# Forward pass of a sequence model with SSD, attention and MLP layers

A Trainium2 kernel in raw Bass, and a series of changes to it. Each change is traced through the code, then its result is given.

`build_program` appends instructions to one queue per engine. `P.do` puts semaphore waits in front of an instruction unless that engine has already waited for as high a count, and returns a token naming the semaphore and count that the instruction raises on completion. Scratch slots come from `Ring` objects, and a slot's `free` holds the token of its last reader, which the next user must wait for. In the SSD part a loop over 8 groups of 6 `block` products feeds `conv_block` or a gate, then `ripen`, which finishes entries through `taps`, `half_tanh` and `silu_end` into one half of `G6`. A generator `ssd_core` per group is resumed once per block by `run(coros)`, so its steps interleave with the blocks of the next two groups.

## The inputs

The reference program's inputs, by name, type and shape:

~~~text
x: float32 [1, 256, 1024]
meta_tokens: float32 [16, 1024]
ln_mix: float32 [2, 1024]
ln_mlp: float32 [2, 1024]
ssd_w_in: float32 [1, 1024, 6176]
ssd_conv_w: float32 [1, 4, 4096]
ssd_conv_b: float32 [1, 4096]
ssd_dt_bias: float32 [1, 32]
ssd_a_log: float32 [1, 32]
ssd_d: float32 [1, 32]
ssd_norm: float32 [1, 2048]
ssd_w_out: float32 [1, 2048, 1024]
mla_w_in: float32 [1, 1024, 672]
mla_q_a_norm: float32 [1, 384]
mla_w_q_b: float32 [1, 384, 1536]
mla_kv_a_norm: float32 [1, 256]
mla_w_kv_b: float32 [1, 256, 2048]
mla_q_norm: float32 [1, 96]
mla_k_norm: float32 [1, 96]
mla_w_out: float32 [1, 1024, 1024]
mlp_w_up: float32 [2, 1024, 4096]
mlp_w_down: float32 [2, 4096, 1024]
mem_2: float32 [1, 256, 1024]
mem_norm_gain_2: float32 [1024]
norm_gains_2: float32 [2, 6, 1024]
ml_w_in_2: float32 [1, 1024, 3080]
ml_b_gate_2: float32 [1, 8]
ml_head_gain_2: float32 [1, 1024]
ml_w_out_2: float32 [1, 1024, 1024]
sb_w_qkv_2: float32 [1, 1024, 3072]
sb_w_out_2: float32 [1, 1024, 1024]
xa_w_q_2: float32 [2, 1024, 1024]
xa_w_kv_2: float32 [2, 1024, 2048]
xa_w_o_2: float32 [2, 1024, 1024]
ffn_w_gate_up_2: float32 [2, 1024, 5632]
ffn_w_down_2: float32 [2, 2816, 1024]
~~~

## The kernel

This version passes the check below. Parts that the changes do not touch are left out, as marked.

~~~python
from contextlib import ExitStack
import concourse.bass as bass
from concourse import mybir
ALU = mybir.AluOpType
ACT = mybir.ActivationFunctionType
AX = mybir.AxisListType
F32 = mybir.dt.float32
F32R = mybir.dt.float32r
T1 = 272
T2 = 256
NMETA = 16
TILES = [(0, 16), (16, 128), (144, 128)]
QUART = [(0, 6), (6, 6), (12, 5), (17, 5)]
COLS = {}
_at = 0
for _n, _w in [("eps", 1), ("one", 1), ("ident", 128), ("tri", 128), ("ntge", 128), ("nones", 128), ("ones", 128),
               ("m384", 384), ("s384", 384), ("n384", 384), ("msk2", 272), ("sel", 31),
               ("cos", 272), ("sin", 272), ("onerow", 256),
               ("lnmix", 16), ("lnmlp", 16), ("convw", 128), ("convb", 32), ("dtb", 1), ("alog", 1), ("ssdd", 16),
               ("ssdn", 16), ("qan", 3), ("kvan", 2), ("qn", 1), ("kn", 1), ("memn", 8), ("ng", 96), ("gatb", 1),
               ("hg", 8)]:
    COLS[_n] = (_at, _w)
    _at += _w
NCOL = _at
WSHAPE = {
# ... lines 26 to 33 left out
NRAW = 4
NWS = 4
LEAD = 3
LEAD_LO = 2
class Program:
    def __init__(self, sem):
        self.sem = sem
        self.queues = {e: [] for e in ("pe", "act", "dve", "pool", "sp")}
        self.seen = {e: {} for e in self.queues}
        self.stage("init")
    def stage(self, name):
        self.cur = {e: [self.sem(f"{e}_{name}"), 0] for e in ("pe", "act", "dve", "pool")}
    def do(self, e, fn, waits, inc=True):
        q = self.queues[e]
        seen = self.seen[e]
        for w in flat(waits):
            s, n = w
            if seen.get(s.name, 0) < n:
                seen[s.name] = n
                q.append(waiting(s, n))
        if not inc:
            q.append(fn)
            return None
        c = self.cur[e]
        c[1] += 1
        q.append(counting(fn, c[0]))
        return (c[0], c[1])
def waiting(s, n):
    return lambda eng: eng.wait_ge(s, n)
def counting(fn, s):
    return lambda eng: fn(eng).then_inc(s, 1)
def flat(ws):
    for w in ws:
        if w is None:
            continue
        if isinstance(w, list):
            yield from flat(w)
        else:
            yield w
class Slot:
    def __init__(self, ap):
        self.ap = ap
        self.free = []
        self.tok = None
class Ring:
    def __init__(self, aps):
        self.slots = [Slot(a) for a in aps]
        self.n = 0
    def next(self):
        s = self.slots[self.n % len(self.slots)]
        self.n += 1
        return s
def build_program(nc, cpack, xin, memin, W, out, plan, record):
    with ExitStack() as ctx:
        tag = "plan_" if plan is None else ""
        def sb(name, shape, dt=F32):
            return ctx.enter_context(nc.sbuf_tensor(tag + name, shape, dt))
        def sem(name):
            return ctx.enter_context(nc.semaphore(tag + name))
        P = Program(sem)
        cp = sb("cp", [128, NCOL])
        def cc(name, i=0, w=None, p0=0, p1=128):
            a, full = COLS[name]
            return cp[p0:p1, a + i:a + i + (full - i if w is None else w)]
        X = sb("X", [128, 8, T1])
        HNH = sb("HNH", [128, 8, T1], F32R)
        HNL = sb("HNL", [128, 8, T1], F32R)
        ASH = sb("ASH", [128, 16, T1], F32R)
        ASL = sb("ASL", [128, 16, T1], F32R)
        RAW = sb("RAW", [128, NRAW, 1024])
        WH = sb("WH", [128, NWS, 1024], F32R)
        WL = sb("WL", [128, NWS, 1024], F32R)
        SCR = sb("SCR", [128, 16128])
        Rbuf = sb("Rbuf", [128, 8, T1])
        SQ = sb("SQ", [128, 4, T1])
        TMP = sb("TMP", [128, 8, T1])
        banks = [ctx.enter_context(nc.psum_tensor(f"{tag}pb{i}", [128, 512], F32)) for i in range(8)]
        dring = Ring(banks[0:3])
        aring = Ring(banks[3:7])
        nring = Ring(banks[7:8])
        Rring = Ring([Rbuf[:, i, :] for i in range(4)])
        Lring = Ring([Rbuf[:, i, :] for i in range(4, 8)])
        SQring = Ring([SQ[:, i, :] for i in range(4)])
        tring = Ring([TMP[:, i, :] for i in range(8)])
        hn_free = []
        as_free = [[] for _ in range(16)]
        def mm(o, l, r, start, stop, waits=(), inc=True, skip=False):
            return P.do("pe", lambda e: e.matmul(o, l, r, start=start, stop=stop, skip_group_check=skip), waits, inc)
        def tp(o, i, waits=(), inc=True):
            n = i.shape[0]
            idn = cc("ident", 0, n, 0, n)
            return P.do("pe", lambda e: e.transpose(o, i, idn), waits, inc)
        def act(o, i, f, waits=(), scale=1.0, bias=0.0, accum=None):
            if accum is None:
                return P.do("act", lambda e: e.activation(o, i, f, bias=bias, scale=scale), waits)
            return P.do("act", lambda e: e.activation(o, i, f, bias=bias, scale=scale, accum_out=accum), waits)
        def tt(eng, o, a, b, op, waits=()):
            return P.do(eng, lambda e: e.tensor_tensor(o, a, b, op), waits)
        def ts(eng, o, a, s1, op0, s2=None, op1=None, waits=()):
            if op1 is None:
                return P.do(eng, lambda e: e.tensor_scalar(o, a, s1, None, op0), waits)
            return P.do(eng, lambda e: e.tensor_scalar(o, a, s1, s2, op0, op1), waits)
        def stt(eng, o, a, s, b, op0, op1, waits=()):
            return P.do(eng, lambda e: e.scalar_tensor_tensor(out=o, in0=a, scalar=s, in1=b, op0=op0, op1=op1), waits)
        def copy(eng, o, a, waits=()):
            if eng == "act":
                return act(o, a, ACT.Copy, waits)
            return P.do(eng, lambda e: e.tensor_copy(o, a), waits)
        def recip(o, a, waits=()):
            return P.do("dve", lambda e: e.reciprocal(o, a), waits)
        def red(o, a, op, negate, waits=()):
            return P.do("dve", lambda e: e.tensor_reduce(o, a, AX.X, op, negate=negate), waits)
        def mset(eng, o, v, waits=()):
            return P.do(eng, lambda e: e.memset(o, v), waits)
        def bc(ap, n):
            return ap.unsqueeze(1).broadcast_to([ap.shape[0], n, ap.shape[1]])
        def bl(ap, n):
            return ap.unsqueeze(2).broadcast_to([ap.shape[0], ap.shape[1], n])
# ... lines 152 to 154 left out
        def dma(o, i, s, waits=()):
            P.do("sp", lambda e: e.dma_start(o, i).then_inc(s, 16), waits, inc=False)
# ... lines 157 to 160 left out
        def tables(name):
            P.queues["act"].append(lambda e: e.preload_act_table_set(name))
        st = {"load": 0, "hi": 0, "lo": 0, "use": 0}
        hi_tok = {}
        split_tok = {}
        used_tok = {}
        def load(i):
            name, r, m = plan[i]
            kc = WSHAPE[name][2]
            w = [split_tok[i - NRAW]] if i >= NRAW else []
            dma(RAW[:, i % NRAW, 0:kc * 128], W[name][r, m], s_raw[i % NRAW], w)
        def high_part(i):
            n = WSHAPE[plan[i][0]][2] * 128
            raw = RAW[:, i % NRAW, 0:n]
            wh = WH[:, i % NWS, 0:n]
            t = act(wh, raw, ACT.Copy, [(s_raw[i % NRAW], 16 * (i // NRAW + 1)),
                                        used_tok[i - NWS] if i >= NWS else None])
            hi_tok[i] = t
        def low_part(i):
            n = WSHAPE[plan[i][0]][2] * 128
            raw = RAW[:, i % NRAW, 0:n]
            wh = WH[:, i % NWS, 0:n]
            wl = WL[:, i % NWS, 0:n]
            split_tok[i] = tt("dve", wl, raw, wh.bitcast(F32), ALU.subtract, [hi_tok[i]])
        def piece(name, r, m):
            i = st["use"]
            st["use"] += 1
            if record is not None:
                record.append((name, r, m))
                split_tok[i] = None
                return i
            assert plan[i] == (name, r, m)
            while st["hi"] < min(i + LEAD + 1, len(plan)) or st["lo"] < min(i + LEAD_LO + 1, len(plan)):
                while st["load"] < len(plan) and (st["load"] < NRAW or st["load"] - NRAW in split_tok):
                    load(st["load"])
                    st["load"] += 1
                if st["hi"] < min(i + LEAD + 1, len(plan)) and st["hi"] < st["load"]:
                    high_part(st["hi"])
                    st["hi"] += 1
                if st["lo"] < min(i + LEAD_LO + 1, st["hi"]):
                    low_part(st["lo"])
                    st["lo"] += 1
            return i
        def block(name, m, xs, T, rows=(0,)):
            b = dring.next()
            o = b.ap[:, 0:T]
            n = 0
            for r in rows:
                i = piece(name, r, m)
                kc = WSHAPE[name][2]
                for k in range(kc):
                    xh, xl, tx = xs[n]
                    w = [b.free if n == 0 else None, split_tok[i] if k == 0 else None, tx]
                    s = i % NWS
                    wh = WH[:, s, k * 128:(k + 1) * 128]
                    wl = WL[:, s, k * 128:(k + 1) * 128]
                    n += 1
                    mm(o, wh, xh, n == 1, False, w, inc=False)
                    mm(o, wh, xl, False, False, inc=False)
                    t = mm(o, wl, xh, False, n == len(xs), inc=(k == kc - 1))
                used_tok[i] = t
            b.tok = t
            return b
        def split_x(src, g, h, l, waits, lo_eng="dve"):
            if g is None:
                t = act(h, src, ACT.Copy, waits)
                return tt(lo_eng, l, src, h.bitcast(F32), ALU.subtract, [t] + list(waits))
            t = act(h, src, ACT.Copy, waits, scale=g)
            return stt(lo_eng, l, src, g, h.bitcast(F32), ALU.mult, ALU.subtract, [t] + list(waits))
        class Sums:
            def __init__(self, T):
                self.T, self.b, self.n, self.pend, self.tok = T, nring.next(), 0, [], None
            def feed(self, a, tok):
                q = SQring.next()
                p = a.shape[0]
                t = act(q.ap[0:p, 0:self.T], a, ACT.Square, [tok, q.free])
                self.pend.append((q, p, t))
                if len(self.pend) > 2:
                    self.product(False)
            def product(self, last):
                q, p, t = self.pend.pop(0)
                self.tok = mm(self.b.ap[:, 0:self.T], cc("ones", 0, 128, 0, p), q.ap[0:p, 0:self.T],
                              self.n == 0, last, [t, self.b.free if self.n == 0 else None])
                q.free = [self.tok]
                self.n += 1
            def table(self, D, ring=Rring):
                while self.pend:
                    self.product(len(self.pend) == 1)
                r = ring.next()
                ra = r.ap[:, 0:self.T]
                t = act(ra, self.b.ap[:, 0:self.T], ACT.Ln, [self.tok, r.free, t_cp], scale=1.0 / D, bias=cc("eps"))
                r.tok = act(ra, ra, ACT.Exp, [t], scale=-0.5)
                self.r, self.D = r, D
            def refined(self):
                r = self.r
                r.tok = newton(r.ap[:, 0:self.T], self.b.ap[:, 0:self.T], self.D, r.tok)
                self.b.free = [r.tok]
                return r
            def end(self, D, ring=Rring):
                self.table(D, ring)
                return self.refined()
        def inv_rms(chunks, D, T, ring=Rring):
            sums = Sums(T)
            for a, tok in chunks:
                sums.feed(a, tok)
            return sums.end(D, ring)
        def newton(r, ss, D, t, dst=None):
            w = tring.next()
            wa = w.ap[0:r.shape[0], 0:r.shape[1]]
            t = stt("dve", wa, ss, 1e-6 * D, r, ALU.add, ALU.mult, [t, w.free])
            t = stt("dve", wa, wa, -0.5 / D, r, ALU.mult, ALU.mult, [t])
            t = stt("dve", r if dst is None else dst, wa, 1.5, r, ALU.add, ALU.mult, [t])
            w.free = [t]
            return t
        xt = [t_x] * 8
        hn = {"free": []}
        class NormIn:
            def __init__(self, gname, gi, t0, T):
                self.g, self.t0, self.T, self.xs, self.sums = (gname, gi), t0, T, [], Sums(T)
            def feed(self, c):
                gname, gi = self.g
                x = X[:, c, self.t0:self.t0 + self.T]
                h, l = HNH[:, c, 0:self.T], HNL[:, c, 0:self.T]
                self.xs.append((h, l, split_x(x, cc(gname, gi * 8 + c, 1), h, l, [xt[c], t_cp, hn["free"]])))
                self.sums.feed(x, xt[c])
            def end(self):
                return self.xs, self.sums.end(1024, Lring)
        def half_tanh(u, T, tok):
            e = tring.next()
            return e, act(e.ap[:, 0:T], u, ACT.Tanh, [tok, e.free])
        def run(coros):
            for c in list(coros):
                if next(c, "end") == "end":
                    coros.remove(c)
        def finish(coros):
            while coros:
                run(coros)
        scr_free = [[]]
        P.stage("ssd")
        at = [0]
        def carve(*shape):
            n = 1
            for s in shape:
                n *= s
            a = SCR[:, at[0]:at[0] + n]
            at[0] += n
            assert at[0] <= 16128, at[0]
            if len(shape) == 2:
                return a.rearrange("p (a b) -> p a b", b=shape[1])
            if len(shape) == 3:
                return a.rearrange("p (a b c) -> p a b c", b=shape[1], c=shape[2])
            return a
        U = carve(2, T1 + 3)
        G6 = carve(2, 6, T1)
        YB = carve(2, 2, T1)
# ... lines 316 to 326 left out
        EE = carve(2, 512)
        CE = carve(512)
        STA = carve(2, 256)
# ... lines 330 to 340 left out
        b.free = [t]
        t = ts("dve", u, u, cc("dtb", 0, 1, 0, 32), ALU.add, waits=[t, t_cp])
        t = act(dtT[0:32, 1, :], u, ACT.Abs, [t])
        t = act(dtT[0:32, 1, :], dtT[0:32, 1, :], ACT.Exp, [t], scale=-1.0)
        t1 = act(dtT[0:32, 2, :], dtT[0:32, 1, :], ACT.Ln, [t], bias=cc("one", 0, 1, 0, 32))
        t2 = ts("dve", dtT[0:32, 3, :], dtT[0:32, 1, :], 1.0, ALU.add, waits=[t])
        t3 = stt("dve", dtT[0:32, 4, :], dtT[0:32, 3, :], -1.0, dtT[0:32, 1, :], ALU.add, ALU.subtract, [t2, t1])
        t4 = recip(dtT[0:32, 3, :], dtT[0:32, 3, :], [t3])
        t5 = tt("dve", dtT[0:32, 4, :], dtT[0:32, 4, :], dtT[0:32, 3, :], ALU.mult, [t4])
        t6 = stt("dve", dtT[0:32, 2, :], u, 0.0, dtT[0:32, 2, :], ALU.max, ALU.add, [t1, t5])
        t_dt = tt("dve", dtT[0:32, 0, :], dtT[0:32, 2, :], dtT[0:32, 4, :], ALU.subtract, [t6])
        t_ae = act(aex[0:32, :], cc("alog", 0, 1, 0, 32), ACT.Exp, [t_cp])
        t_adt = ts("dve", dtT[0:32, 5, :], dtT[0:32, 0, :], aex[0:32, 0:1], ALU.mult, -1.0, ALU.mult,
                   [t_dt, t_ae])
        def dt_core():
# ... lines 356 to 365 left out
            for i, (o, L) in enumerate(TILES):
                mm(b.ap[0:L, 64 * i:64 * i + 32], cc("tri", 0, L, 0, L), adk[0:L, i, :], True, True,
                   [t_k, b.free], inc=False)
                t = mm(b.ap[:, 64 * i + 32:64 * i + 64], cc("ones", 0, 128, 0, L), adk[0:L, i, :], True, True)
            for i, (o, L) in enumerate(TILES):
                t2 = copy("dve", acs[0:L, i, :], b.ap[0:L, 64 * i:64 * i + 32], [t])
# ... lines 372 to 379 left out
        gfree = [[], []]
        yfree = [[], []]
        ufree = [[], []]
        nU = [0]
        s_free = {"cbm": [[], []], "xdt": [[], []], "xdd": [[], []], "btk": [[], []], "EE": [[], []], "CE": [],
                  "STA": [[], []]}
        def silu_to(dst, u, T, tok, w):
            e, t = half_tanh(u, T, tok)
            t = stt("dve", dst, e.ap[:, 0:T], 1.0, u, ALU.add, ALU.mult, [t, w])
            e.free = [t]
            return t
        late = []
        def conv_block(ch, b, dst, w):
            j = nU[0] % 2
            nU[0] += 1
            t = tt("dve", U[:, j, 3:3 + T1], b.ap[:, 0:T1], Rt, ALU.mult, [b.tok, R.tok, ufree[j], t_pad])
            b.free = [t]
            v = tring.next()
            va = v.ap[:, 0:T1]
            t = act(va, U[:, j, 3:3 + T1], ACT.Identity, [t, v.free], scale=cc("convw", 96 + ch, 1),
                    bias=cc("convb", ch, 1))
            return v, t, (ch, j)
        def taps(v, t, cu):
            if cu:
                ch, j = cu
                va = v.ap[:, 0:T1]
                for k in range(3):
                    t = stt("dve", va, U[:, j, k:k + T1], cc("convw", 32 * k + ch, 1), va, ALU.mult, ALU.add, [t])
                ufree[j] = [t]
            return t
        def ssd_core(g, G, gtok, s):
# ... lines 411 to 414 left out
            def prepare(i):
                o, L = TILES[i]
                q = (3 * g + i) % 2
                b = aring.next()
                mm(b.ap[0:L, 0:L], G[:, 2, o:o + L], G[:, 3, o:o + L], True, True, [b.free, gtok[2], gtok[3]],
                   inc=False)
                tp(b.ap[0:L, 128:256], G[:, 0, o:o + L], [gtok[0]], inc=False)
                t = tp(b.ap[0:L, 256:384], G[:, 1, o:o + L], [gtok[1]])
                if i < 2:
                    t = tp(b.ap[0:L, 384:512], G[:, 2, o:o + L])
                a = aring.next()
                for h in range(4):
                    ta = mm(a.ap[:, 128 * h:128 * h + L],
                            adk[0:L, i, 4 * g + h:4 * g + h + 1].broadcast_to([L, 128]),
                            cc("tri", 0, L, 0, L), True, True, [a.free, dtd["tok"]], inc=(h == 3))
                t1 = tt("dve", cbm[0:L, q, 0:L], b.ap[0:L, 0:L], cc("tri", 0, L, 0, L), ALU.mult,
                        [t, s_free["cbm"][q]])
                xd = xdt[0:L, q, :].rearrange("p (h d) -> p h d", h=4)
                t2 = tt("dve", xd, b.ap[0:L, 128:384].rearrange("p (h d) -> p h d", h=4),
                        bl(dtk[0:L, i, 4 * g:4 * g + 4], 64), ALU.mult, [s_free["xdt"][q], dtd["tok"]])
                t3 = None
                if i < 2:
                    t3 = copy("dve", btk[0:L, i, :], b.ap[0:L, 384:512], [s_free["btk"][i]])
                    t3b = tt("dve", xdd[0:L, i, :].rearrange("p (h d) -> p h d", h=4), xd,
                             bl(dte[0:L, i, 4 * g:4 * g + 4], 64), ALU.mult, [t2, s_free["xdd"][i]])
                    t3 = [t3, t3b]
                b.free = [t3, t2]
                tce = None
                A4 = a.ap[:, :].rearrange("p (h l) -> p h l", h=4)
                if i:
                    te = act(CE[:, :], a.ap[:, :], ACT.Exp, [ta, s_free["CE"]])
                    tce = tt("pool", CE[:, :].rearrange("p (h l) -> p h l", h=4),
                             CE[:, :].rearrange("p (h l) -> p h l", h=4), bc(G[:, 3, o:o + L], 4), ALU.mult,
                             [te])
                    ta = te
                E4 = EE[:, q, :].rearrange("p (h l) -> p h l", h=4)
                for h in range(4):
                    td = act(E4[0:L, h, 0:L], A4[0:L, h, 0:L], ACT.Relu, [ta, s_free["EE"][q]], scale=-1.0,
                             bias=acs[0:L, i, 4 * g + h:4 * g + h + 1])
                a.free = [td]
                te = act(E4[0:L, :, 0:L], E4[0:L, :, 0:L], ACT.Exp, [td], scale=-1.0)
                prep[i] = [te, t2, t3, tce, t1]
            def weigh(i):
                o, L = TILES[i]
                q = (3 * g + i) % 2
                E4 = EE[:, q, :].rearrange("p (h l) -> p h l", h=4)
                tm = tt("dve", E4[0:L, :, 0:L], E4[0:L, :, 0:L], bc(cbm[0:L, q, 0:L], 4), ALU.mult,
                        [prep[i][0], prep[i][4]])
                s_free["cbm"][q] = [tm]
                prep[i][0] = tm
            def apply(i):
                o, L = TILES[i]
                q = (3 * g + i) % 2
                tm, t2, t3, tce, _ = prep[i]
                yb = aring.next()
                E4 = EE[:, q, :].rearrange("p (h l) -> p h l", h=4)
                for h in range(4):
                    o_ = yb.ap[64 * (h % 2):64 * (h % 2) + 64, 128 * (h // 2):128 * (h // 2) + L]
                    t = mm(o_, xdt[0:L, q, 64 * h:64 * h + 64], E4[0:L, h, 0:L], True, i == 0,
                           [yb.free, tm, t2], inc=(h == 3 and i == 0))
                    if i:
                        t = mm(o_, STA[:, i - 1, 64 * h:64 * h + 64], CE[:, 128 * h:128 * h + 128], False, True,
                               [sttok, tce], inc=(h == 3))
                s_free["EE"][q] = [t]
                s_free["xdt"][q] = [t]
                if i:
                    s_free["CE"] = [t]
                    s_free["STA"][i - 1] = [t]
                sbk = ts_ = None
                if i < 2:
                    sbk = aring.next()
                    ts_ = mm(sbk.ap[:, 0:256], btk[0:L, i, :], xdd[0:L, i, :], True, True, [sbk.free, t3])
                    s_free["xdd"][i] = [ts_]
                    s_free["btk"][i] = [ts_]
                prep[i] = (yb, t, sbk, ts_)
            def take(i):
                nonlocal sttok
                o, L = TILES[i]
                yb, t, sbk, ts_ = prep[i]
                for c in range(2):
                    ty = stt("dve", y[:, c, o:o + L], G[:, c, o:o + L], cc("ssdd", 2 * g + c, 1),
                             yb.ap[:, 128 * c:128 * c + L], ALU.mult, ALU.add, [t, yfree[s], gtok[c]])
                    ytok[c] = ty
                yb.free = [ty]
                if i < 2:
                    if i == 0:
                        sttok = copy("dve", STA[:, 0, :], sbk.ap[:, 0:256], [ts_, s_free["STA"][0]])
                    else:
                        v = STA[:, 1, :].rearrange("p (h d) -> p h d", h=4)
                        tv = tt("dve", v, STA[:, 0, :].rearrange("p (h d) -> p h d", h=4),
                                bl(dec[:, 4 * g:4 * g + 4], 64), ALU.mult, [s_free["STA"][1], dtd["tok"]])
                        sttok = tt("dve", STA[:, 1, :], STA[:, 1, :], sbk.ap[:, 0:256], ALU.add, [tv, ts_])
                        s_free["STA"][0] = [s_free["STA"][0], tv]
                    sbk.free = [sttok]
            prepare(0)
            yield
            weigh(0)
            prepare(1)
            yield
            apply(0)
            weigh(1)
            yield
            take(0)
            yield
            apply(1)
            prepare(2)
            yield
            take(1)
            weigh(2)
            yield
            yield
            apply(2)
            yield
            take(2)
            t = tt("dve", y[:, :, :], y[:, :, :], G[:, 4:6, :], ALU.mult, [ytok, gtok[4], gtok[5]])
            gfree[s] = [t]
            yield
            sums = Sums(T1)
            for c in range(2):
                sums.feed(y[:, c, :], t)
            yield
            sums.table(256)
            yield
            r = sums.refined()
            yield
            vs = []
            for c in range(2):
                v = tring.next()
                tv = tt("dve", v.ap[:, 0:T1], y[:, c, :], r.ap[:, 0:T1], ALU.mult, [r.tok, v.free])
                vs.append((v, tv))
            for c in range(2):
                v, tv = vs[c]
                ca = 2 * g + c
                t2 = split_x(v.ap[:, 0:T1], cc("ssdn", ca, 1), ASH[:, ca, 0:T1], ASL[:, ca, 0:T1],
                             [tv, as_free[ca]])
                v.free = [t2]
                as_tok[ca] = t2
            r.free = [tv]
            yfree[s] = [tv]
        as_tok = [None] * 16
        def silu_end(v, e, te, dst, w, gtok, j):
            gtok[j] = stt("dve", dst, e.ap[:, 0:T1], 1.0, v.ap[:, 0:T1], ALU.add, ALU.mult, [te, w])
            e.free = v.free = [gtok[j]]
        coros = [dt_core()]
        run(coros)
        fresh = []
        def ripen(keep=1):
            if late:
                silu_end(*late.pop())
            if len(fresh) > keep:
                v, t, cu, dst, w, gt_, j = fresh.pop(0)
                t = taps(v, t, cu)
                e, te = half_tanh(v.ap[:, 0:T1], T1, t)
                late.append((v, e, te, dst, w, gt_, j))
        for g in range(8):
            s = g % 2
            G = G6[:, s]
            gtok = [None] * 6
            for j in range(6):
                b = block("ssd", 6 * g + j, xs, T1)
                if j < 4:
                    ch = 2 * g + j if j < 2 else (16 + g if j == 2 else 24 + g)
                    v, t, cu = conv_block(ch, b, G[:, j, :], gfree[s])
                else:
                    v = tring.next()
                    cu = None
                    t = stt("dve", v.ap[:, 0:T1], b.ap[:, 0:T1], 0.5, Rt, ALU.mult, ALU.mult, [b.tok, v.free])
                    b.free = [t]
                fresh.append((v, t, cu, G[:, j, :], gfree[s], gtok, j))
                ripen()
                hn["free"] = [b.tok]
                run(coros)
                if j == 4:
                    coros.append(ssd_core(g, G, gtok, s))
        ripen(0)
        ripen(0)
        R.free = [gtok[5]]
        def down_to_x(name, xs, T, t0, rows=(0,), scale=None, ni=None, between=None):
            for m in range(8):
                if between:
                    between()
                b = block(name, m, xs, T, rows)
                d = X[:, m, t0:t0 + T]
                if scale is None:
                    t = tt("dve", d, d, b.ap[:, 0:T], ALU.add, [b.tok, xt[m]])
                    b.free = [t]
                else:
                    v = tring.next()
                    t = tt("dve", v.ap[:, 0:T], b.ap[:, 0:T], scale.ap[:, 0:T], ALU.mult, [b.tok, v.free, scale.tok])
                    b.free = [t]
                    scale.free = [t]
                    t = tt("pool", d, d, v.ap[:, 0:T], ALU.add, [t, xt[m]])
                    v.free = [t]
                xt[m] = t
# ... lines 609 to 638 left out
            def down(q, ni=None):
                ax = [(ASH[:, c, 0:T1], ASL[:, c, 0:T1], toks[c]) for c in range((q % 2) * 8, (q % 2) * 8 + 8)]
                t = down_to_x(f"down{layer}", ax, T1, 0, rows=(q,), scale=R2, ni=ni)
                for c in range((q % 2) * 8, (q % 2) * 8 + 8):
                    as_free[c] = [t]
# ... lines 644 to 668 left out
        for j in range(6):
            b = block("mlain", j, xs, T1)
            if j < 5:
                t = tt("dve", ql[:, j, :], b.ap[:, 0:T1], Rt, ALU.mult, [b.tok, R.tok])
                qtok.append(t)
            else:
                t_kpe = tt("dve", kpr[64:128, 0, :], b.ap[64:128, 0:T1], Rt[64:128, :], ALU.mult, [b.tok, R.tok])
                t = t_kpe
# ... lines 677 to 680 left out
        for j in range(5):
            g = cc("qan", j, 1) if j < 3 else cc("kvan", j - 3, 1)
            t = split_x(ql[:, j, :], g, ASH[:, j, 0:T1], ASL[:, j, 0:T1], [qtok[j], as_free[j]])
            lx.append((ASH[:, j, 0:T1], ASL[:, j, 0:T1], t))
        Rkv = inv_rms([(ql[:, j, :], qtok[j]) for j in range(3, 5)], 256, T1, Lring)
        def column_sums(b, c, q, p, first, last, waits, inc):
            for i, o in enumerate((0, 16, 144)):
                t = mm(b.ap[:, c + i:c + i + 1], q[0:p, o:o + 128], cc("ones", 0, 1, 0, p), first, last,
                       waits, inc=inc and i == 2)
            return t
        RC = carve(16)
        qs = []
        for j in range(3):
            q = SQring.next()
            t = act(q.ap[:, 0:T1], ql[:, j, :], ACT.Square, [qtok[j], q.free])
            qs.append((q, t))
        b = aring.next()
        for i, o in enumerate((0, 16, 144)):
            for j in range(3):
                q, t = qs[j]
                t = mm(b.ap[:, i:i + 1], q.ap[:, o:o + 128], cc("ones", 0, 1), j == 0, j == 2, [t, b.free])
                q.free = [t]
        t = act(RC[:, 0:3], b.ap[:, 0:3], ACT.Ln, [t], scale=1.0 / 384, bias=cc("eps"))
# ... lines 704 to 711 left out
        t4 = tt("dve", kpr[64:96, 0, :], kpr[64:96, 0, :], cc("cos", 0, T1, 64, 96), ALU.mult, [t])
        t_kpr = tt("dve", kpr[64:96, 0, :], kpr[64:96, 0, :], v.ap[64:96, 0:T1], ALU.add, [t3, t4])
        v.free = [t_kpr]
        ktok = [None] * 16
        vfree = [[], []]
        vtok = []
        def v_core(c, s, tv):
            b = aring.next()
            for i, (o, L) in enumerate(TILES):
                t = tp(b.ap[0:L, 128 * i:128 * i + 128], vT[:, s, o:o + L], [tv, b.free], inc=(i == 2))
            vfree[s] = [t]
            for i, (o, L) in enumerate(TILES):
                t2 = copy("dve", vtk[0:L, i, 128 * c:128 * c + 128], b.ap[0:L, 128 * i:128 * i + 128], [t])
            b.free = [t2]
            vtok.append(t2)
            yield
        ksum = {}
        def k_core(h, t_n):
            q = SQring.next()
            t = act(q.ap[0:64, 0:T1], Kt[0:64, h, :], ACT.Square, [t_n, q.free])
            yield
            if h == 0:
                ksum["b"] = nring.next()
                mm(ksum["b"].ap[0:16, 0:T1], cc("ones", 0, 16, 64, 96), kpr[64:96, 1, :], True, False,
                   [t_ksq, ksum["b"].free], inc=False)
            t = mm(ksum["b"].ap[0:16, 0:T1], cc("sel", 15 - h, 16, 0, 64), q.ap[0:64, 0:T1], False, h == 15, [t])
            q.free = [t]
            ksum["t"] = t
# ... lines 740 to 747 left out
        for c in range(8):
            b = block("wk", c, lx[3:5], T1)
            for e in range(2):
                tn = tt("dve", Kt[0:64, 2 * c + e, :], b.ap[64 * e:64 * e + 64, 0:T1],
                        Rkv.ap[64 * e:64 * e + 64, 0:T1], ALU.mult, [b.tok, Rkv.tok])
                run(coros)
                coros.append(k_core(2 * c + e, tn))
            b.free = [tn]
        Rkv.free = [tn]
        finish(coros)
        RK = carve(T1)
# ... lines 759 to 763 left out
        SC = 96 ** -0.5
# ... lines 765 to 767 left out
        PB = TMP
        obank = {}
        SS = carve(2, 432)
        PT = carve(2, 656)
        MX = carve(2, 12)
        sfree = [[], []]
        pfree = [[], []]
        RH = carve(3, 16)
        def q_core(h, s, bq, tq):
            u = h % 3
            Q = Qt[:, u, :]
# ... lines 779 to 781 left out
            t2 = stt("dve", v.ap[64:96, 0:T1], bq.ap[96:128, 0:T1], cc("qn", 0, 1, 96, 128),
                     cc("sin", 0, T1, 96, 128), ALU.mult, ALU.mult, [v.free])
            q = SQring.next()
            tsq = act(q.ap[0:96, 0:T1], bq.ap[0:96, 0:T1], ACT.Square, [t2, q.free])
            bq.free = [tsq]
            tn = tt("dve", Q[64:96, :], Q[64:96, :], v.ap[64:96, 0:T1], ALU.add, [t, t2])
            v.free = [tn]
            bk = aring.next()
# ... lines 790 to 808 left out
            K = Kt[:, h, :]
# ... lines 810 to 815 left out
            S = SS[:, s, :]
            M = MX[:, s, :]
# ... lines 818 to 821 left out
            for n, Lq, c0, w, bk, k0, msk in segs:
                t = stt("dve", S[0:Lq, c0:c0 + w], bk.ap[0:Lq, k0:k0 + w], RH[0:Lq, u, 6 + n:7 + n], msk, ALU.mult,
                        ALU.add, [ta, tb, sfree[s], t_rh])
                bk.free = [t]
                t = red(M[0:Lq, n:n + 1], S[0:Lq, c0:c0 + w], ALU.max, True, [t])
                tr.append(t)
            te = []
            for n, Lq, c0, w, bk, k0, msk in segs:
                te.append(act(S[0:Lq, c0:c0 + w], S[0:Lq, c0:c0 + w], ACT.Exp, [tr[n]], bias=M[0:Lq, n:n + 1],
                              accum=M[0:Lq, 4 + n:5 + n]))
            yield
# ... lines 833 to 845 left out
            T_ = PT[:, s, :]
# ... lines 847 to 858 left out
            mm(o[:, 0:272], vtk[0:16, 0, vc:vc + 64], T_[0:16, 0:272], True, False,
               [t2, t3, vtok[-1], ob.free if e == 0 else None], inc=False, skip=True)
            mm(o[:, 16:272], vtk[:, 1, vc:vc + 64], T_[:, 272:528], False, False, inc=False, skip=True)
            t = mm(o[:, 144:272], vtk[:, 2, vc:vc + 64], T_[:, 528:656], False, True, skip=True)
# ... lines 863 to 868 left out
        def step(h):
            if 0 <= h < 16:
                next(heads[h], None)
        for h in range(20):
            step(h - 3)
            step(h - 2)
            if h < 16:
                b = block("wqb", h, lx[0:3], T1)
                lastb = b.tok
                heads.append(q_core(h, h % 2, b, b.tok))
                step(h)
            step(h - 1)
# ... lines 881 to 890 left out
        Y = carve(8, T2)
        MR = carve(8, T2)
        MX2 = sb("MX2", [128, 16])
        RM = sb("RM", [128, T2])
        KM = carve(8, T2)
        VM = SCR[:, at[0]:at[0] + 2048].rearrange("p (i d) -> p i d", i=2)
# ... lines 897 to 903 left out
        def post(name, ax, gi, nxt, filler=()):
            toks = []
            sums = Sums(T2)
            for m in range(8):
                b = block(name, m, ax, T2)
                t = copy("dve", Y[:, m, :], b.ap[:, 0:T2], [b.tok, yf["free"]])
                b.free = [t]
                toks.append(t)
                sums.feed(Y[:, m, :], t)
            return b.tok, post_norm(toks, sums, gi, nxt, filler)
        def post_norm(toks, sums, gi, nxt, filler=()):
# ... lines 915 to 917 left out
            r = sums.end(1024)
            ni = NormIn(*nxt) if nxt else None
            ft = []
            for m in range(8):
                if m + 2 < len(filler):
                    filler[m + 2]()
                t = stt("dve", Y[:, m, :], Y[:, m, :], cc("ng", gi * 8 + m, 1), r.ap[:, 0:T2], ALU.mult, ALU.mult,
                        [r.tok, toks[m], t_cp])
                d = X[:, m, NMETA:T1]
                xt[m] = tt("pool" if m % 2 else "dve", d, d, Y[:, m, :], ALU.add, [t, xt[m]])
                ft.append(xt[m])
                if ni:
                    ni.feed(m)
# ... lines 931 to 935 left out
        def transposed(src, tsrc, dst, wfree, eng="dve"):
            b = aring.next()
            tp(b.ap[:, 0:128], src[:, 0:128], [tsrc, b.free], inc=False)
            t = tp(b.ap[:, 128:256], src[:, 128:256])
            t2 = copy(eng, dst, b.ap[:, 0:256].rearrange("p (i d) -> p i d", i=2), [t, wfree])
            b.free = [t2]
            return t, t2
# ... lines 943 to 946 left out
        def mem_split():
            mx.clear()
            for c in range(8):
                tok = split_x(MR[:, c, :], cc("memn", c, 1), ASH[:, 8 + c, 0:T2], ASL[:, 8 + c, 0:T2],
                              [t_mem, as_free[8 + c]])
                mx.append((ASH[:, 8 + c, 0:T2], ASL[:, 8 + c, 0:T2], tok))
        def k_block(layer, m):
            def f():
                b = block(f"xkv{layer}", m, mx, T2)
                ktk[m] = tt("dve", KM[:, m, :], b.ap[:, 0:T2], RM[:, :], ALU.mult, [b.tok, t_rm, kvf["free"]])
                b.free = [ktk[m]]
                for c in range(8, 16):
                    as_free[c] = [b.tok]
            return f
        def v_end():
            v, c = vpend.pop()
            t, t2 = transposed(v.ap[:, 0:T2], v.tok, VM[:, :, 128 * c:128 * c + 128], kvf["free"])
            v.free = [t]
            vtk4[c] = t2
        def v_block(layer, c):
            def f():
                b = block(f"xkv{layer}", 8 + c, mx, T2)
                v = tring.next()
                v.tok = tt("dve", v.ap[:, 0:T2], b.ap[:, 0:T2], RM[:, :], ALU.mult, [b.tok, v.free, t_rm])
                b.free = [v.tok]
                if vpend:
                    v_end()
                vpend.append((v, c))
                for k in range(8, 16):
                    as_free[k] = [b.tok]
            return f
        def cross(layer, ni, filler, nxt):
# ... lines 979 to 985 left out
            QX = carve(2, 2, T2)
            S = carve(2, 2, T2)
            PT = carve(2, 2, T2)
# ... lines 989 to 992 left out
            def core(h, s, tq):
# ... lines 994 to 1000 left out
                M = MX2[:, 8 * s:8 * s + 8]
# ... lines 1002 to 1107 left out
        KQ = carve(2, 2, T2)
# ... lines 1109 to 1113 left out
        SO = carve(2, 2, T2)
        HH = carve(2, 2, T2)
# ... lines 1116 to 1123 left out
        b.free = [t]
        t = ts("dve", g[0][0:64, :], g[0][0:64, :], cc("gatb", 0, 1, 0, 64), ALU.add, waits=[t])
        t = act(g[0][0:64, :], g[0][0:64, :], ACT.Tanh, [t], scale=1.0 / 15)
        t = ts("dve", g[0][0:64, :], g[0][0:64, :], 15.0, ALU.mult, waits=[t])
# ... lines 1128 to 1138 left out
        def gate_core():
            b = aring.next()
            tp(b.ap[:, 0:4], g[2][0:4, 0:128], [t_w, b.free], inc=False)
            t = tp(b.ap[:, 4:8], g[2][0:4, 128:256])
            wkd["t"] = copy("dve", wk[:, :, :], b.ap[:, 0:8].rearrange("p (i h) -> p i h", i=2), [t])
            b.free = [wkd["t"]]
            yield
# ... lines 1146 to 1153 left out
        def ml_core(h, s, tkq, tvs, tso):
# ... lines 1155 to 1158 left out
            E = E3[:, s, :]
# ... lines 1160 to 1186 left out
            B = EBm[:, s, :]
# ... lines 1188 to 1193 left out
            H = HH[:, s]
# ... lines 1195 to 1266 left out
        QK = carve(2, 2, T2)
# ... lines 1268 to 1279 left out
        def sb_core(c, s, tqk, tv):
# ... lines 1281 to 1293 left out
            for e in range(2):
                z, t = zs[e]
                L = Ls[:, e, :]
# ... lines 1297 to 1304 left out
            for e in range(2):
                z, t = zs[e]
                L = Ls[:, e, :]
# ... lines 1308 to 1357 left out
        for c in range(8):
            dma(out[:, c, :], X[:, c, NMETA:T1], s_out, [xt[c]])
        P.queues["sp"].append(lambda e: e.wait_ge(s_out, 128))
        if record is not None:
            return
# ... lines 1363 to 1365 left out
        def _(e):
            for f in P.queues["sp"]:
                f(e)
        @block_.tensor
        def _(e):
            for f in P.queues["pe"]:
                f(e)
        @block_.scalar
        def _(e):
            for f in P.queues["act"]:
                f(e)
        @block_.vector
        def _(e):
            for f in P.queues["dve"]:
                f(e)
        @block_.gpsimd
        def _(e):
            for f in P.queues["pool"]:
                f(e)
def make_plan(nc, ap_cpack, ap_x, ap_mem, W, out):
    record = []
    build_program(nc, ap_cpack, ap_x, ap_mem, W, out, None, record)
    return record
def kernel(**inputs):
# ... lines 1390 to 1393 left out
    def lay(w, r, kc):
        m = w.shape[1] // 128
        return np.ascontiguousarray(
            w.reshape(r, kc, 128, m, 128).transpose(0, 3, 2, 1, 4)).reshape(r, m, 128, kc * 128)
    def padded(w, m, at=0):
        o = np.zeros((w.shape[0], m), np.float32)
        o[:, at:at + w.shape[1]] = w
        return o
# ... lines 1402 to 1447 left out
    C = np.zeros((128, NCOL), np.float32)
    def put(name, a, i=0, p0=0):
        c = COLS[name][0] + i
        C[p0:p0 + a.shape[0], c:c + a.shape[1]] = a
    def colm(v):
        return v.reshape(-1, 128).T
# ... lines 1454 to 1502 left out
    def feat(a):
        return np.ascontiguousarray(a.T.reshape(8, 128, a.shape[0]).transpose(1, 0, 2))
# ... lines 1505 to 1510 left out
    ap = {n: nc.dram_tensor(n, list(a.shape), mybir.dt.float32, kind="ExternalInput").ap() for n, a in arrays.items()}
    out = nc.dram_tensor("out_0", [128, 8, T2], mybir.dt.float32, kind="ExternalOutput").ap()
    W = {n: ap["in_w_" + n] for n in arr}
# ... lines 1514 to 1519 left out
~~~

## The check

Each version is built for the chip and then run in the instruction-level simulator with its race detector on. The run must end, and the outputs must be finite and agree with the reference within bounds. A version can fail by a data race (a PSUM bank conflict among them), a semaphore race, a deadlock, NaN or inf, wrong values, a read of memory that it has not written, or a refusal by the build. The simulator fills memory that was never written with NaN and refuses most reads of bytes that still belong to an earlier tile.

## Change 1, to the kernel above

~~~diff
--- before.py
+++ after.py
@@ -493,7 +493,7 @@
                 yb, t, sbk, ts_ = prep[i]
                 for c in range(2):
                     ty = stt("dve", y[:, c, o:o + L], G[:, c, o:o + L], cc("ssdd", 2 * g + c, 1),
-                             yb.ap[:, 128 * c:128 * c + L], ALU.mult, ALU.add, [t, yfree[s], gtok[c]])
+                             yb.ap[:, 128 * c:128 * c + L], ALU.mult, ALU.add, [t, yfree[s]])
                     ytok[c] = ty
                 yb.free = [ty]
                 if i < 2:
~~~

The change removes `gtok[c]` from the wait list of the `scalar_tensor_tensor` in `take`, leaving `t` and `yfree[s]`. Two things are to be checked: whether the PE token `t` is ordered after the `silu_end` writes of both `G[:, 0]` and `G[:, 1]`, and whether `ytok[c]` still covers all that the later multiply of `y` needs.

`prepare(i)` queues on PE a transpose of `G[:, 0, o:o + L]` with wait `[gtok[0]]` and one of `G[:, 1, o:o + L]` with wait `[gtok[1]]`. Both tokens exist by then: `silu_end` handles j = 0 and 1 at blocks 2 and 3 of the group, and the core is first resumed at block 5. `apply(i)` is a later step, and its `t` is the `h == 3` matmul. The Trainium skill's page "TensorE: Matmul & The Clock Gate" says that matmuls start and complete in program order, so the increment behind `t` follows both PE waits. Each `gtok` counts a completed `silu_end` write, so a DVE wait on `t` stands after both.

The later multiply reads `y` and `G[:, 4:6, :]` and waits on `[ytok, gtok[4], gtok[5]]`. The `G` operand has its own two tokens. `ytok[0]` and `ytok[1]` come from `take(2)`, behind `take(0)` and `take(1)` on the same DVE queue, so all six writes of `y` are counted. The removed token covered nothing else.

Verdict: it passes the check.

Result: the version passed the check.

## Change 2, to the kernel above

~~~diff
--- before.py
+++ after.py
@@ -229,23 +229,22 @@
             return stt(lo_eng, l, src, g, h.bitcast(F32), ALU.mult, ALU.subtract, [t] + list(waits))
         class Sums:
             def __init__(self, T):
-                self.T, self.b, self.n, self.pend, self.tok = T, nring.next(), 0, [], None
+                self.T, self.b, self.n, self.pend, self.tok = T, nring.next(), 0, None, None
             def feed(self, a, tok):
                 q = SQring.next()
                 p = a.shape[0]
                 t = act(q.ap[0:p, 0:self.T], a, ACT.Square, [tok, q.free])
-                self.pend.append((q, p, t))
-                if len(self.pend) > 2:
-                    self.product(False)
-            def product(self, last):
-                q, p, t = self.pend.pop(0)
-                self.tok = mm(self.b.ap[:, 0:self.T], cc("ones", 0, 128, 0, p), q.ap[0:p, 0:self.T],
-                              self.n == 0, last, [t, self.b.free if self.n == 0 else None])
-                q.free = [self.tok]
-                self.n += 1
+                self.flush(False)
+                self.pend = (q, p, t)
+            def flush(self, last):
+                if self.pend:
+                    q, p, t = self.pend
+                    self.tok = mm(self.b.ap[:, 0:self.T], cc("ones", 0, 128, 0, p), q.ap[0:p, 0:self.T],
+                                  self.n == 0, last, [t, self.b.free if self.n == 0 else None])
+                    q.free = [self.tok]
+                    self.n += 1
             def table(self, D, ring=Rring):
-                while self.pend:
-                    self.product(len(self.pend) == 1)
+                self.flush(True)
                 r = ring.next()
                 ra = r.ap[:, 0:self.T]
                 t = act(ra, self.b.ap[:, 0:self.T], ACT.Ln, [self.tok, r.free, t_cp], scale=1.0 / D, bias=cc("eps"))
~~~

The change makes `Sums` hold one pending square instead of up to two, issuing each product at the next `feed` and the final one in `table`. Two things are to be checked: whether every square enters the sum exactly once with `start` and `stop` on the right products, and whether `self.b.free` already names the `nring` bank's last reader when the first product is issued.

`flush` issues the stored square's product and leaves `pend` set, but `feed` overwrites `pend` in the same call, and in the printed code `table` is called once per `Sums`, from `end` or by `ssd_core`. With N feeds, feeds 2 to N issue squares 1 to N-1 with `stop` False, and `table` issues square N with True. `start` is `self.n == 0`, true for the first product alone. Every square enters once, and at most one older square is outstanding among four `SQring` slots.

`nring` has one bank, and the first product moves up to the second `feed`. `refined` sets `self.b.free = [r.tok]`; that token is `newton`'s last instruction, chained behind the `Ln` and the first `stt`, which read the bank. Core g feeds at its tenth resume, block 2 of group g+2; core g-1 ran `refined` at its twelfth, block 4 of group g+1, four blocks earlier. `inv_rms` feeds and ends in one call, and `post_norm` runs `sums.end(1024)` before it builds `NormIn`. In each case `self.b.free` already names the last reader.

Verdict: it passes the check.

Result: the version passed the check.

## Change 3, to the kernel above

~~~diff
--- before.py
+++ after.py
@@ -559,13 +559,15 @@
         run(coros)
         fresh = []
         def ripen(keep=1):
-            if late:
-                silu_end(*late.pop())
             if len(fresh) > keep:
                 v, t, cu, dst, w, gt_, j = fresh.pop(0)
                 t = taps(v, t, cu)
                 e, te = half_tanh(v.ap[:, 0:T1], T1, t)
+                if late:
+                    silu_end(*late.pop())
                 late.append((v, e, te, dst, w, gt_, j))
+            elif late:
+                silu_end(*late.pop())
         for g in range(8):
             s = g % 2
             G = G6[:, s]
~~~

The change moves the older entry's `silu_end` in `ripen` after the `taps` and `half_tanh` of the next one, with an `elif` for draining. Two things are to be checked: whether `gtok[0]` to `gtok[3]` are set before `prepare(0)` uses them, and whether the `tring` slot that `half_tanh` takes is never one whose contents the pending `silu_end` has yet to read.

Entry j = 3 enters `late` at block 4 and goes through `silu_end` at block 5, inside `ripen`. That block's `run(coros)` comes afterwards and gives the core its first resume, which runs `prepare(0)`. Entries 0 to 2 are finished at blocks 2 to 4, so `gtok[0]` to `gtok[3]` are set in time.

`tring` has eight slots. At block 4 of group g+2 the gate takes one for entry 4's `v`; call it slot 0. `half_tanh` takes 1, and core g, at its twelfth resume, takes 2 in `newton`. At block 5 the gate takes 3, `half_tanh` 4, and the core's last step 5 and 6. At block 0 of group g+3 `conv_block` takes 7, and `half_tanh` for entry 5 comes round to slot 0.

Entry 4 is still in `late`, and its `silu_end`, which reads `v.ap` on DVE and sets `v.free`, is queued only after this. The Tanh on ACT waits for entry 5's value and for the slot's stale `free`. Nothing orders its write of `TMP` against the DVE read: a data race, first for g = 0.

Verdict: it fails with a data race.

Result: the version failed with a data race.

~~~text
RaceCondition: Single-core race (core 0)
WRITE(TMP) without proper synchronization with prior op READ(TMP) which is DVE instruction #179, but this WRITE is only synchronized with DVE instructions through #178.
Prior Instruction I-18771 : DVE TensorScalarPtr out=[dt.float32@SCR_set+1638:[[16128, 128], [1, 272]]] in=[dt.float32@TMP_set+1088:[[2176, 128], [1, 272]], 1, dt.float32@TMP_set:[[2176, 128], [1, 272]]] op0=AluOpType.add reverse0=False op1=AluOpType.mult reverse1=False apply_transpose=False is_tensor_scalar_addr=False is_scalar_tensor_tensor=True is_tensor_tensor_scan=False negate_second_output=False  update:S[dve_ssd]++1
Current Instruction I-15248 : ACT Activation out=[dt.float32@TMP_set:[[2176, 128], [1, 272]]] in=[dt.float32@TMP_set+816:[[2176, 128], [1, 272]], 0, 1, 0] func=ActivationFunctionType.Tanh  update:S[act_ssd]++1
~~~
